# A change to a kernel

A Trainium2 kernel in Tile for eight cores. Each change is traced through the code before it is run; then its result is given, and at the end why.

## The inputs

From the reference program:

~~~python
D_MODEL = 1024
BATCH = 1
SEQ = 2048
DEPTH = 1
CTX_LEN = 256
GRID_W = 64
D_FOURIER = 512
N_FOURIER_GROUPS = 4
FOURIER_GROUP = D_FOURIER // N_FOURIER_GROUPS
D_RET = 512
N_RET_HEADS = 4
RET_HEAD_DIM = D_RET // N_RET_HEADS
D_MIX = D_FOURIER + D_RET
IN_SPLITS = (D_FOURIER, 2 * D_FOURIER, 2 * D_FOURIER + D_RET,
             2 * D_FOURIER + 2 * D_RET, 2 * D_FOURIER + 3 * D_RET)
D_IN = 2 * D_FOURIER + 4 * D_RET
RET_CHUNK = 128
ROPE_BASE = 10000.0
QK_SCALE = RET_HEAD_DIM ** -0.5
EPS = 1e-6
kernel_name = "hymba_fnet_retnet_prefix_dit_block"
_drawn_inputs = setup_float32
def setup_float32(seed: int = 0) -> dict:
    key = jax.random.key(0)
    ks = jax.random.split(key, 16)
    n = jax.random.normal
    base_gamma = 1.0 - 2.0 ** (-5.0 - np.arange(N_RET_HEADS, dtype=np.float32))
    base_logit = jnp.asarray(np.log(base_gamma / (1.0 - base_gamma)), jnp.float32)
    return {
        "x": n(ks[0], (BATCH, SEQ, D_MODEL), jnp.float32),
        "c": n(ks[1], (BATCH, D_MODEL), jnp.float32),
        "ctx": n(ks[2], (BATCH, CTX_LEN, D_MODEL), jnp.float32),
        "c_ctx": n(ks[3], (D_MODEL,), jnp.float32),
        "w_ada": n(ks[4], (DEPTH, D_MODEL, 3 * D_MODEL), jnp.float32) * (0.5 * D_MODEL ** -0.5),
        "b_ada": n(ks[5], (DEPTH, 3 * D_MODEL), jnp.float32) * 0.01,
        "g_pre": 1.0 + 0.02 * n(ks[6], (DEPTH, D_MODEL), jnp.float32),
        "g_post": 1.0 + 0.02 * n(ks[7], (DEPTH, D_MODEL), jnp.float32),
        "w_in": n(ks[8], (DEPTH, D_MODEL, D_IN), jnp.float32) * D_MODEL ** -0.5,
        "w_fourier": n(ks[9], (DEPTH, N_FOURIER_GROUPS, FOURIER_GROUP, FOURIER_GROUP), jnp.float32) * FOURIER_GROUP ** -0.5,
        "decay_logit": base_logit[None, None, :] + 0.05 * n(ks[10], (DEPTH, 2, N_RET_HEADS), jnp.float32),
        "ret_gn_gain": 1.0 + 0.02 * n(ks[11], (DEPTH, D_RET), jnp.float32),
        "w_out": n(ks[12], (DEPTH, D_MIX, D_MODEL), jnp.float32) * D_MIX ** -0.5,
    }
def setup_float32(seed=0):
    import zlib
    import numpy as np
    out = dict(_drawn_inputs(seed))
    spreads = {}
    factors = {'b_ada': 4.183, 'g_pre': 5.489, 'g_post': 8.0, 'ret_gn_gain': 8.0}
    for name, (base, spread) in spreads.items():
        noise = np.random.default_rng([zlib.crc32(name.encode()), seed]).standard_normal(out[name].shape)
        drawn = base * np.exp(spread * noise) if base else spread * noise
        out[name] = __import__('jax').numpy.asarray(drawn.astype(out[name].dtype))
    for name, factor in factors.items():
        out[name] = (out[name] * factor).astype(out[name].dtype)
    return out
def setup_inputs():
    return {k: jnp.asarray(v).astype(jnp.bfloat16) for k, v in setup_float32(0).items()}
~~~

## The kernel

This version passes the check below.

~~~python
import math
import numpy as np
import ml_dtypes
from concourse import mybir, bass
from concourse.libnrt import PhysicalAddress, get_dma_mask_from_physical, logical_to_physical_core_id
BF = mybir.dt.bfloat16
F32 = mybir.dt.float32
ACT = mybir.ActivationFunctionType
ALU = mybir.AluOpType
ENG = mybir.EngineType
GROUP = [list(range(8))]
EPS = 1e-6
DEPTH = 3
def input_shard_spec():
    ax = ("core_a", "core_b", "hbm")
    return {"w_ada": (None, None, ax), "b_ada": (None, ax), "x": (None, ax, None)}
def _consts():
    bf = ml_dtypes.bfloat16
    p = np.arange(128)
    dft = np.zeros((8, 128, 8, 2, 2, 128), np.float32)
    for r in range(8):
        for par in range(2):
            n = 128 * np.arange(8)[:, None, None] + p[None, :, None]
            ang = 2 * np.pi * ((n * (256 * r + 2 * p + par)[None, None, :]) % 2048) / 2048
            dft[r, :, :, par, 0, :] = np.cos(ang).transpose(1, 0, 2)
            dft[r, :, :, par, 1, :] = np.sin(ang).transpose(1, 0, 2)
    inv = 10000.0 ** (-np.arange(32, dtype=np.float32) / 32)
    rot = np.zeros((8, 128, 2, 2, 128), np.float32)
    for r in range(8):
        for t in range(2):
            pos = 256 * r + 128 * t + p
            ar = (pos // 64)[:, None] * inv[None, :]
            ac = (pos % 64)[:, None] * inv[None, :]
            rot[r, :, t, 0, :] = np.concatenate([np.cos(ar), np.cos(ar), np.cos(ac), np.cos(ac)], 1)
            rot[r, :, t, 1, :] = np.concatenate([-np.sin(ar), np.sin(ar), -np.sin(ac), np.sin(ac)], 1)
    a128 = 2 * np.pi * ((p[:, None] * p[None, :]) % 128) / 128
    cm = np.concatenate([np.eye(128), np.cos(a128) / 512, -np.sin(a128) / 512], 1)
    d = p[None, :] - p[:, None]
    cols = np.stack([127 - p, p, 255 - p, p, 127 - p, 128 + p], 1)
    cd = np.concatenate([np.maximum(d, 0), np.maximum(-d, 0),
                         np.broadcast_to(p + 1, (128, 128)), np.broadcast_to(128 - p, (128, 128)), cols], 1)
    return dft.reshape(8, 128, 4096).astype(bf), rot.reshape(8, 128, 512).astype(bf), np.concatenate([cm, cd], 1).astype(bf)
def kernel(tc, ins, outs):
    nc = tc.nc
    x, ctx = ins["x"][0], ins["ctx"][0]
    w_ada, b_ada = ins["w_ada"][0], ins["b_ada"][0]
    w_in, w_out = ins["w_in"][0], ins["w_out"][0]
    out = outs[0][0]
    dft_np, rot_np, cm_np = _consts()
    dft_d = nc.inline_tensor(dft_np, name="dft_tab")
    rot_d = nc.inline_tensor(rot_np, name="rot_tab")
    cm_d = nc.inline_tensor(cm_np, name="cm_tab")
    pid = nc.partition_id()
    hd = pid // 2
    with tc.sbuf_pool(name="sb", bufs=1) as sb, tc.sbuf_pool(name="wk", bufs=2) as wk, \
            tc.psum_pool(name="ps", bufs=1) as ps, \
            tc.manual_schedule(engines={ENG.PE, ENG.Activation, ENG.DVE, ENG.Pool, ENG.SP}):
        def pa(name, shape=(128, 512), dt=F32):
            return ps.tile(list(shape), dt, name=name, tag="a", bufs=4)
        def pt(name, shape, dt=BF):
            return ps.tile(list(shape), dt, name=name, tag="t", bufs=2)
        cs = sb.tile([128, 8, 2], BF, name="cs")
        cst = sb.tile([128, 2, 8], BF, name="cst")
        wa = sb.tile([128, 8, 384], BF, name="wa", tag="s1")
        cm = sb.tile([128, 384 + 518], BF, name="cm")
        vrow = sb.tile([32, 128], BF, name="vrow")
        dl = sb.tile([128, 2, 4], BF, name="dl")
        xt = sb.tile([128, 2, 1024], BF, name="xt")
        ct = sb.tile([128, 2, 1024], BF, name="ct", tag="ct")
        wpair = [sb.tile([128, 2, 8, 512], BF, name="w%d" % i, tag="w%d" % i) for i in range(3)]
        W_V, W_K, W_F, W_Q, W_FG, W_RG = (wpair[0][:, 0], wpair[0][:, 1], wpair[1][:, 0], wpair[1][:, 1],
                                          wpair[2][:, 0], wpair[2][:, 1])
        wo = sb.tile([128, 8, 1024], BF, name="wo")
        wc = sb.tile([128, 8, 192], BF, name="wc")
        dft = sb.tile([128, 8, 2, 256], BF, name="dft")
        rot = sb.tile([128, 2, 2, 128], BF, name="rot")
        wf = sb.tile([128, 4, 128], BF, name="wf")
        eps = sb.tile([128, 1], F32, name="eps")
        lnsc = sb.tile([128, 1], F32, name="lnsc")
        warm = sb.tile([128, 1], F32, name="warm")
        nc.vector.memset(vrow[:], 0.0)
        nc.vector.memset(eps[:], EPS)
        mhalf = sb.tile([128, 2], F32, name="mhalf")
        nc.vector.memset(mhalf[:], -0.5)
        nc.vector.memset(lnsc[:], -0.5 * math.log(128.0))
        nc.scalar.dma_start(out=cst[:, 0, :], in_=ins["c"][0].rearrange("(p j) -> p j", p=128))
        nc.scalar.dma_start(out=cst[:, 1, :], in_=ins["c_ctx"].rearrange("(p j) -> p j", p=128))
        nc.scalar.activation(warm[:], eps[:], ACT.Exp)
        inflight = []
        def load(o, i):
            dma = nc.sync.dma_start(out=o, in_=i)
            if len(inflight) >= DEPTH + 3:
                tc.add_manual_dep(dma.ins, inflight[-DEPTH].ins.name,
                                  mybir.DependencyInfo(mybir.DependencyClass.Sync, mybir.DependencyReason.DATA))
            inflight.append(dma)
        wav = w_ada.rearrange("(p j) n -> p j n", p=128)
        load(wa[:, 0:4], wav[:, 0:4])
        load(wa[:, 4:8], wav[:, 4:8])
        load(cm[:], cm_d[:, :])
        nc.gpsimd.dma_start(out=vrow[20:23, :], in_=b_ada.rearrange("(a f) -> a f", f=128))
        nc.gpsimd.dma_start(out=vrow[0:8, :], in_=ins["g_pre"][0].rearrange("(a f) -> a f", f=128))
        nc.gpsimd.dma_start(out=vrow[8:16, :], in_=ins["g_post"][0].rearrange("(a f) -> a f", f=128))
        nc.gpsimd.dma_start(out=vrow[16:20, :], in_=ins["ret_gn_gain"][0].rearrange("(a f) -> a f", f=128))
        nc.gpsimd.dma_start(out=dl[:].rearrange("p a b -> p (a b)"),
                            in_=ins["decay_logit"][0].rearrange("a b -> (a b)").partition_broadcast(128))
        load(xt[:], x.rearrange("(t p) d -> p t d", p=128))
        win = w_in.rearrange("(k p) n -> p k n", p=128)
        def load_w(o, col):
            for h in range(2):
                load(o[:, 4 * h:4 * h + 4], win[:, 4 * h:4 * h + 4, col:col + 512])
        load_w(W_V, 2048)
        load(rot[:].rearrange("p a b c -> p (a b c)"), rot_d[bass.ds(pid, 1)][0])
        load_w(W_K, 1536)
        load_w(W_F, 0)
        load(ct[:], ctx.rearrange("(t p) d -> p t d", p=128))
        load(wc[:, :, 0:128], win[:, :, bass.ds(hd * 128 + 1536, 128)])
        load(wc[:, :, 128:192], win[:, :, bass.ds(pid * 64 + 2048, 64)])
        load_w(W_Q, 1024)
        load_w(W_FG, 512)
        load_w(W_RG, 2560)
        load(wf[:], ins["w_fourier"][0].rearrange("g c d -> c g d"))
        for h in range(2):
            load(dft[:, 4 * h:4 * h + 4].rearrange("p a b c -> p (a b c)"), dft_d[bass.ds(pid, 1), :, 2048 * h:2048 * h + 2048][0])
        wov = w_out.rearrange("(k p) n -> p k n", p=128)
        for h in range(4):
            load(wo[:, 2 * h:2 * h + 2], wov[:, 2 * h:2 * h + 2])
        ident = cm[:, 0:128]
        D0 = 384
        csf = sb.tile([128, 2, 8], F32, name="csf")
        nc.scalar.activation(csf[:], cst[:], ACT.Exp, scale=-1.0)
        nc.vector.tensor_scalar(csf[:], csf[:], 1.0, None, ALU.add)
        nc.vector.reciprocal(csf[:], csf[:])
        nc.vector.tensor_tensor(cs[:].rearrange("p j c -> p c j"), csf[:], cst[:], ALU.mult)
        ada_ps = pa("ada_ps", (128, 3, 2))
        for j in range(8):
            for b in range(3):
                nc.tensor.matmul(ada_ps[:, b, :], wa[:, j, 128 * b:128 * b + 128], cs[:, j, :], start=j == 0 and b == 0, stop=j == 7,
                                 skip_group_check=True)
        vps = pt("vps", (128, 32))
        nc.tensor.transpose(vps[:], vrow[:], ident[0:32, 0:32])
        vc = sb.tile([128, 32], F32, name="vc")
        nc.vector.tensor_copy(vc[:], vps[:])
        ada = sb.tile([128, 3, 2], F32, name="ada")
        nc.vector.tensor_tensor(ada[:], ada_ps[:], vc[:, 20:23].unsqueeze(2).to_broadcast([128, 3, 2]), ALU.add)
        def row_stats(src, name):
            ss = sb.tile([128, 2], F32, name=name + "ss")
            xn = sb.tile([128, 2, 1024], BF, name=name + "xn", tag="xn")
            j0 = wk.tile([128, 1024], BF, name="j0", tag="junk", bufs=1)
            j1 = wk.tile([128, 1024], BF, name="j1", tag="junk2", bufs=1)
            nc.scalar.activation(j0[:], src[:, 0, :], ACT.Square, scale=1.0 / 32, accum_out=ss[:, 0:1])
            nc.vector.scalar_tensor_tensor(j1[:], src[:, 1, :], 1.0 / 1024, src[:, 1, :], ALU.mult, ALU.mult, accum_out=ss[:, 1:2])
            nc.gpsimd.tensor_scalar(ss[:], ss[:], EPS, None, ALU.add)
            nc.gpsimd.tensor_tensor(ss[:], ss[:], mhalf[:], ALU.pow)
            for t in range(2):
                nc.vector.tensor_scalar(xn[:, t, :], src[:, t, :], ss[:, t:t + 1], None, ALU.mult)
            return xn
        def flip(xn):
            tps = []
            for q in range(2):
                tp = pt("tp", (128, 4, 256))
                for i in range(4):
                    for t in range(2):
                        k = 4 * q + i
                        nc.tensor.transpose(tp[:, i, 128 * t:128 * t + 128], xn[:, t, 128 * k:128 * k + 128], ident)
                tps.append(tp)
            return tps
        def modulate(tps, which, name):
            hT = sb.tile([128, 8, 256], BF, name=name, tag=name)
            for k in range(8):
                tp = tps[k // 4][:, k % 4, :]
                if k % 2 == 0:
                    nc.vector.tensor_scalar(hT[:, k, :], tp, smul[:, k, which:which + 1], sadd[:, k, which:which + 1],
                                            ALU.mult, ALU.add)
                else:
                    nc.scalar.activation(hT[:, k, :], tp, ACT.Identity, bias=sadd[:, k, which:which + 1],
                                         scale=smul[:, k, which:which + 1])
            return hT
        xn = row_stats(xt, "x")
        adall = sb.tile([128, 8, 6], F32, name="adall")
        with tc.collective(replica_groups=GROUP, shared_outs=[adall[:]], sems=1) as cc:
            inc = cc.remote_dma_broadcast_einops(adall[:], ada[:].rearrange("p a b -> p (a b)"), remote_sem=cc.sems[0],
                                                 repeat="R p f -> S p R f")
            cc.wait_inc(cc.sems[0], inc, acquire=[adall[:]])
        tps = flip(xn)
        lg = sb.tile([128, 2, 4], F32, name="lg")
        lt = sb.tile([128, 2, 4], F32, name="lt")
        nc.vector.tensor_scalar(lg[:], dl[:], 0.0, None, ALU.min)
        nc.vector.tensor_scalar(lt[:], dl[:], 0.0, None, ALU.max)
        nc.vector.tensor_tensor(lt[:], lg[:], lt[:], ALU.subtract)
        nc.scalar.activation(lt[:], lt[:], ACT.Exp)
        nc.scalar.activation(lt[:], lt[:], ACT.Ln, bias=1.0)
        nc.vector.tensor_tensor(lg[:], lg[:], lt[:], ALU.subtract)
        kd = sb.tile([128, 2, 4], F32, name="kd")
        nc.vector.tensor_tensor(kd[:], lg[:], cm[:, D0 + 512:D0 + 514].unsqueeze(2).to_broadcast([128, 2, 4]), ALU.mult)
        nc.scalar.activation(kd[:], kd[:], ACT.Exp)
        av = adall[:].rearrange("p r (b c) -> p (r b) c", c=2)
        smul = sb.tile([128, 8, 2], F32, name="smul")
        sadd = sb.tile([128, 8, 2], F32, name="sadd")
        nc.vector.scalar_tensor_tensor(smul[:], av[:, 8:16, :], 1.0, vc[:, 0:8].unsqueeze(2).to_broadcast([128, 8, 2]),
                                       ALU.add, ALU.mult)
        nc.vector.tensor_copy(sadd[:], av[:, 0:8, :])
        gcol = sb.tile([128, 8], BF, name="gcol")
        hT = modulate(tps, 0, "hT")
        nc.vector.tensor_tensor(gcol[:], av[:, 16:24, 0], vc[:, 8:16], ALU.mult)
        own = sb.tile([128, 2], F32, name="own")
        nc.gpsimd.tensor_copy(own[:].unsqueeze(2), lg[:, :, bass.ds(hd, 1)])
        marg = sb.tile([128, 3, 4, 128], F32, name="marg", tag="s2")
        mtmp = sb.tile([128, 4, 128], F32, name="mtmp")
        def bh(col):
            return cm[:, D0 + col:D0 + col + 128].unsqueeze(1).to_broadcast([128, 4, 128])
        def lb(d):
            return lg[:, d, :].unsqueeze(2).to_broadcast([128, 4, 128])
        nc.gpsimd.tensor_tensor(marg[:, 0], bh(0), lb(0), ALU.mult)
        nc.gpsimd.tensor_tensor(mtmp[:], bh(128), lb(1), ALU.mult)
        nc.gpsimd.tensor_tensor(marg[:, 0], marg[:, 0], mtmp[:], ALU.add)
        nc.gpsimd.tensor_tensor(marg[:, 1], bh(256), lb(0), ALU.mult)
        nc.gpsimd.tensor_tensor(marg[:, 2], bh(384), lb(1), ALU.mult)
        def project(w, t, name):
            pp = pa(name)
            for k in range(8):
                nc.tensor.matmul(pp[:], hT[:, k, 128 * t:128 * t + 128], w[:, k, :], start=k == 0, stop=k == 7)
            return pp
        vb = sb.tile([128, 2, 512], BF, name="vb")
        vs = sb.tile([128, 2, 4, 2, 2, 64], BF, name="vs")
        for t in range(2):
            vp = project(W_V, t, "vp")
            nc.scalar.copy(vb[:, t, :], vp[:])
            for d in range(2):
                nc.vector.tensor_tensor(vs[:, t, :, :, d, :], vb[:, t, :].rearrange("p (h e c) -> p h e c", h=4, e=2),
                                        kd[:, d, :].unsqueeze(2).unsqueeze(3).to_broadcast([128, 4, 2, 64]), ALU.mult)
        def rotary(w, t, r):
            qp = project(w, t, "qp")
            qb = wk.tile([128, 512], BF, name="qb", tag="qb")
            nc.scalar.copy(qb[:], qp[:])
            t1 = wk.tile([128, 512], BF, name="t1", tag="t1")
            t2 = wk.tile([128, 512], BF, name="t2", tag="t2")
            nc.vector.tensor_tensor(t1[:].rearrange("p (h d) -> p h d", h=4), qb[:].rearrange("p (h d) -> p h d", h=4),
                                    rot[:, t, 0, :].unsqueeze(1).to_broadcast([128, 4, 128]), ALU.mult)
            tv = t2[:].rearrange("p (h a s i) -> p h a s i", h=4, a=2, s=2)
            qv = qb[:].rearrange("p (h a s i) -> p h a s i", h=4, a=2, s=2)
            sv = rot[:, t, 1, :].rearrange("p (a s i) -> p a s i", a=2, s=2)
            for s in range(2):
                nc.vector.tensor_tensor(tv[:, :, :, s, :], qv[:, :, :, 1 - s, :],
                                        sv[:, :, s, :].unsqueeze(1).to_broadcast([128, 4, 2, 32]), ALU.mult)
            nc.vector.tensor_tensor(r[:, t, :], t1[:], t2[:], ALU.add)
        kr = sb.tile([128, 2, 512], BF, name="kr")
        for t in range(2):
            rotary(W_K, t, kr)
        f = sb.tile([128, 2, 512], BF, name="f")
        sb1 = sb.tile([128, 8, 2, 128], BF, name="sb1", tag="sbx")
        fp = project(W_F, 0, "fp")
        nc.scalar.copy(f[:, 0, :], fp[:])
        for t in range(2):
            for hp in range(2):
                sp = pa("sp", (128, 2, 256))
                for i in range(2):
                    h = 2 * hp + i
                    nc.tensor.matmul(sp[:, i, :], kr[:, t, 128 * h:128 * h + 128],
                                     vs[:, t, h].rearrange("p a b c -> p (a b c)"), start=True, stop=True)
                dst = sb1[:, 4 * hp:4 * hp + 4, t, :]
                srcv = sp[:].rearrange("p i (e c) -> p (i e) c", e=2)
                if hp == 0:
                    nc.scalar.copy(dst, srcv)
                else:
                    nc.vector.tensor_copy(dst, srcv)
        cn = row_stats(ct, "c")
        rb1 = sb.tile([128, 8, 2, 128], BF, name="rb1", tag="rbx")
        with tc.collective(replica_groups=GROUP, shared_outs=[rb1[:]], sems=1) as cc:
            inc = cc.remote_dma_broadcast_einops(rb1[:].rearrange("p r a b -> p r (a b)"), sb1[:].rearrange("p r a b -> p r (a b)"),
                                                 remote_sem=cc.sems[0], rearrange="R p S f -> S p R f")
            cc.wait_inc(cc.sems[0], inc, acquire=[rb1[:]])
        fp = project(W_F, 1, "fp")
        nc.scalar.copy(f[:, 1, :], fp[:])
        fe = sb.tile([128, 8, 2, 512], BF, name="fe")
        with tc.collective(replica_groups=GROUP, shared_outs=[fe[:]], sems=1) as cc:
            inc = cc.remote_dma_broadcast_einops(fe[:].rearrange("p r a b -> p r (a b)"), f[:].rearrange("p a b -> p (a b)"),
                                                 remote_sem=cc.sems[0], repeat="R p f -> S p R f")
            cc.wait_inc(cc.sems[0], inc, acquire=[fe[:]])
        kdc = sb.tile([128, 2, 2], F32, name="kdc")
        nc.vector.tensor_tensor(kdc[:], cm[:, D0 + 514:D0 + 518].rearrange("p (a b) -> p a b", a=2),
                                own[:].unsqueeze(1).to_broadcast([128, 2, 2]), ALU.mult)
        nc.scalar.activation(kdc[:], kdc[:], ACT.Exp)
        gam = sb.tile([128, 2], F32, name="gam")
        nc.scalar.activation(gam[:], own[:], ACT.Exp, scale=128.0)
        a1 = sb.tile([128, 2, 64, 16], F32, name="a1")
        c1 = sb.tile([128, 2, 64, 16], F32, name="c1", tag="s2")
        for d in range(2):
            nc.gpsimd.tensor_copy(a1[:, d].rearrange("p e c -> p (e c)"), gam[:, d:d + 1].to_broadcast([128, 1024]))
        nc.gpsimd.memset(a1[:, 0, :, 0], 0.0)
        nc.gpsimd.memset(a1[:, 1, :, 15], 0.0)
        ctps = flip(cn)
        hcT = modulate(ctps, 1, "hcT")
        kvc = sb.tile([128, 2, 256], BF, name="kvc")
        for t in range(2):
            cp = pa("cp", (128, 192))
            for k in range(8):
                nc.tensor.matmul(cp[:], hcT[:, k, 128 * t:128 * t + 128], wc[:, k, :], start=k == 0, stop=k == 7)
            nc.scalar.copy(kvc[:, t, 0:128], cp[:, 0:128])
            nc.vector.tensor_tensor(kvc[:, t, 128:256].rearrange("p (d e) -> p d e", d=2),
                                    cp[:, 128:192].unsqueeze(1).to_broadcast([128, 2, 64]),
                                    kdc[:, t, :].unsqueeze(2).to_broadcast([128, 2, 64]), ALU.mult)
        dec = sb.tile([128, 3, 4, 128], BF, name="dec")
        nc.scalar.activation(dec[:], marg[:], ACT.Exp, bias=lnsc[:])
        qr = sb.tile([128, 2, 512], BF, name="qr")
        rotary(W_Q, 0, qr)
        stp = pa("stp", (128, 2, 64))
        for t in range(2):
            nc.tensor.matmul(stp[:].rearrange("p d e -> p (d e)"), kvc[:, t, 0:128], kvc[:, t, 128:256], start=t == 0, stop=t == 1)
        sb2 = sb.tile([128, 16, 2, 64], BF, name="sb2", tag="sbx")
        so = sb.tile([128, 2, 64, 16], BF, name="so", tag="s1")
        r1 = rb1[:].rearrange("p r t (d e) -> p d e (r t)", d=2)
        nc.vector.tensor_copy(c1[:, 0, :, 0], stp[:, 0, :])
        nc.vector.tensor_copy(c1[:, 1, :, 15], stp[:, 1, :])
        nc.scalar.copy(c1[:, 0, :, 1:16], r1[:, 0, :, 0:15])
        nc.gpsimd.tensor_copy(c1[:, 1, :, 0:15], r1[:, 1, :, 1:16])
        fl = [[q[:, d].rearrange("p e c -> p (e c)") for q in (so, a1, c1)] for d in range(2)]
        nc.vector.tensor_tensor_scan(*fl[0], 0.0, ALU.mult, ALU.add)
        nc.vector.tensor_tensor_scan(*[q[:, ::-1] for q in fl[1]], 0.0, ALU.mult, ALU.add)
        nc.scalar.copy(sb2[:, :, 0, :].rearrange("p c e -> p e c"), so[:, 0])
        nc.gpsimd.tensor_copy(sb2[:, :, 1, :].rearrange("p c e -> p e c"), so[:, 1])
        rb2 = sb.tile([128, 8, 2, 128], BF, name="rb2", tag="rbx")
        with tc.collective(replica_groups=GROUP, shared_outs=[rb2[:]], sems=1) as cc:
            inc = cc.remote_dma_broadcast_einops(rb2[:].rearrange("p r a b -> p r (a b)"),
                                                 sb2[:].rearrange("p (r t) d e -> p r (t d e)", t=2),
                                                 remote_sem=cc.sems[0], rearrange="R p S f -> S p R f")
            cc.wait_inc(cc.sems[0], inc, acquire=[rb2[:]])
        rotary(W_Q, 1, qr)
        gtab = sb.tile([128, 1024], BF, name="gtab")
        for i in range(2):
            gt = pa("gt")
            for j in range(4):
                k = 4 * i + j
                nc.tensor.matmul(gt[:, 128 * j:128 * j + 128], gcol[:, k:k + 1].to_broadcast([128, 128]), ident, start=True, stop=True)
            nc.scalar.copy(gtab[:, 512 * i:512 * i + 512], gt[:])
        qT = sb.tile([128, 2, 3, 4, 128], BF, name="qT")
        kT = sb.tile([128, 2, 4, 128], BF, name="kT")
        for t in range(2):
            kp = pt("kp", (128, 4, 128))
            for h in range(4):
                nc.tensor.transpose(kp[:, h, :], kr[:, t, 128 * h:128 * h + 128], ident)
            nc.scalar.copy(kT[:, t], kp[:])
        sg = sb.tile([128, 8, 256], BF, name="sg")
        def gate(half, w):
            for m in range(2):
                gp = pa("gp", (128, 2, 256))
                for i in range(2):
                    c = 128 * (2 * m + i)
                    for k in range(8):
                        nc.tensor.matmul(gp[:, i, :], w[:, k, c:c + 128], hT[:, k, :], start=k == 0, stop=k == 7)
                b = 4 * half + 2 * m
                nc.scalar.activation(sg[:, b:b + 2, :], gp[:], ACT.Silu)
                if half == 1:
                    for i in range(2):
                        nc.vector.tensor_scalar(sg[:, b + i, :], sg[:, b + i, :], vc[:, 16 + 2 * m + i:17 + 2 * m + i], None, ALU.mult)
        gate(0, W_FG)
        for t in range(2):
            kp = pt("kp", (128, 4, 128))
            for h in range(4):
                nc.tensor.transpose(kp[:, h, :], qr[:, t, 128 * h:128 * h + 128], ident)
            nc.scalar.copy(qT[:, t, 0], kp[:])
            for d in range(2):
                nc.vector.tensor_tensor(qT[:, t, 1 + d], qT[:, t, 0], dec[:, 1 + d], ALU.mult)
        gate(1, W_RG)
        sT = sb.tile([128, 2, 4, 128], BF, name="sT")
        for t in range(2):
            scp = pa("scp", (128, 4, 128))
            for h in range(4):
                nc.tensor.matmul(scp[:, h, :], kT[:, t, h, :], qT[:, t, 0, h, :], start=True, stop=True)
            nc.vector.tensor_tensor(sT[:, t], scp[:], dec[:, 0], ALU.mult)
        fs = sb.tile([128, 2, 8, 512], BF, name="fs", tag="w0")
        fa = fe[:, 0:4].rearrange("p r t c -> p (r t) c")
        fb = fe[:, 4:8].rearrange("p r t c -> p (r t) c")
        nc.vector.tensor_tensor(fs[:, 0], fa, fb, ALU.add)
        nc.gpsimd.tensor_tensor(fs[:, 1, 0:4], fa[:, 0:4], fb[:, 0:4], ALU.subtract)
        nc.vector.tensor_tensor(fs[:, 1, 4:8], fa[:, 4:8], fb[:, 4:8], ALU.subtract)
        zT = sb.tile([128, 8, 256], BF, name="zT", tag="hcT")
        ab = sb.tile([128, 2, 4, 128], BF, name="ab")
        for i in range(2):
            abp = pa("abp")
            nc.tensor.matmul(abp[:], cm[:, 128 + 128 * i:256 + 128 * i], wf[:].rearrange("p g d -> p (g d)"), start=True, stop=True)
            nc.scalar.copy(ab[:, i].rearrange("p g d -> p (g d)"), abp[:])
        pcs = {}
        def fourier(g):
            eo = pa("eo", (128, 2, 2, 128))
            for par in range(2):
                for T in range(8):
                    nc.tensor.matmul(eo[:, par].rearrange("p c l -> p (c l)"), fs[:, par, T, 128 * g:128 * g + 128], dft[:, T, par, :],
                                     start=T == 0, stop=T == 7)
            pc = wk.tile([128, 2, 2, 128], BF, name="pc", tag="pc")
            nc.scalar.copy(pc[:].rearrange("p c a l -> p a c l"), eo[:])
            pcs[g] = pc
        def fourier_out(g):
            pc = pcs[g]
            yp = pa("yp", (128, 2, 128))
            for i in range(2):
                nc.tensor.matmul(yp[:].rearrange("p a l -> p (a l)"), ab[:, i, g, :], pc[:, i].rearrange("p a l -> p (a l)"), start=i == 0, stop=i == 1)
            nc.vector.tensor_tensor(zT[:, g, :].rearrange("p (l a) -> p a l", a=2), yp[:],
                                    sg[:, g, :].rearrange("p (l a) -> p a l", a=2), ALU.mult)
        ons = {}
        def ret_out(t):
            op = pa("op", (128, 4, 128))
            for h in range(4):
                nc.tensor.matmul(op[:, h, :], sT[:, t, h, :], vb[:, t, 128 * h:128 * h + 128], start=True, stop=False)
                for d in range(2):
                    nc.tensor.matmul(op[:, h, :].rearrange("p (a b) -> p a b", a=2), qT[:, t, 1 + d, h, :],
                                     rb2[:, 2 * h:2 * h + 2, t, 64 * d:64 * d + 64], start=False, stop=d == 1)
            st = wk.tile([128, 4, 6], F32, name="st", tag="st")
            mv = wk.tile([128, 4, 2], F32, name="mv", tag="mv")
            for h in range(4):
                nc.vector.bn_stats(st[:, h, :], op[:, h, :])
                nc.vector.bn_aggr(mv[:, h, :], st[:, h, :])
            rs = wk.tile([128, 4], F32, name="rs", tag="rs")
            nc.scalar.activation(rs[:], mv[:, :, 1], ACT.Sqrt, bias=eps[:])
            nc.vector.reciprocal(rs[:], rs[:])
            on = wk.tile([128, 4, 128], BF, name="on", tag="on")
            for h in range(4):
                nc.vector.tensor_scalar(on[:, h, :], op[:, h, :], mv[:, h, 0:1], rs[:, h:h + 1], ALU.subtract, ALU.mult)
            ons[t] = on
        def ret_flip(t):
            otp = pt("otp", (128, 4, 128))
            for h in range(4):
                nc.tensor.transpose(otp[:, h, :], ons[t][:, h, :], ident)
            nc.vector.tensor_tensor(zT[:, 4:8, 128 * t:128 * t + 128], otp[:], sg[:, 4:8, 128 * t:128 * t + 128], ALU.mult)
        fourier(0)
        fourier(1)
        fourier_out(0)
        ret_out(0)
        fourier(2)
        fourier_out(1)
        ret_out(1)
        fourier(3)
        fourier_out(2)
        ret_flip(0)
        ret_flip(1)
        fourier_out(3)
        o = sb.tile([128, 2, 1024], BF, name="o", tag="ct")
        oe = [sb.tile([128, 8, 1024], BF, name="oe%d" % i, tag="w%d" % i) for i in range(2)]
        for t in range(2):
            yps = ps.tile([128, 2, 512], F32, name="yps", tag="y", bufs=1)
            for i in range(2):
                for k in range(8):
                    nc.tensor.matmul(yps[:, i, :], zT[:, k, 128 * t:128 * t + 128], wo[:, k, 512 * i:512 * i + 512],
                                     start=k == 0, stop=k == 7)
            ms = wk.tile([128, 2], F32, name="ms", tag="ms")
            junk = wk.tile([128, 1024], BF, name="junk", tag="junk", bufs=1)
            yt = sb.tile([128, 2, 512], F32, name="yt", tag="s2")
            for i in range(2):
                nc.scalar.activation(junk[:, 512 * i:512 * i + 512], yps[:, i, :], ACT.Square, scale=1.0 / 32, accum_out=ms[:, i:i + 1])
                nc.vector.tensor_tensor(yt[:, i], yps[:, i, :], gtab[:, 512 * i:512 * i + 512], ALU.mult)
            nc.vector.tensor_tensor(ms[:, 0:1], ms[:, 0:1], ms[:, 1:2], ALU.add)
            nc.scalar.activation(ms[:, 0:1], ms[:, 0:1], ACT.Sqrt, bias=eps[:])
            nc.vector.reciprocal(ms[:, 0:1], ms[:, 0:1])
            nc.vector.scalar_tensor_tensor(o[:, t, :], yt[:].rearrange("p a b -> p (a b)"), ms[:, 0:1], xt[:, t, :], ALU.mult, ALU.add)
            with tc.collective(replica_groups=GROUP, shared_outs=[oe[t][:]], sems=1, alternate_barrier_sems=True) as cc:
                for arm in tc.SwitchCoreId([ENG.Pool, ENG.SP]):
                    r = arm.logical % 8
                    ph0 = logical_to_physical_core_id(arm.logical - r, arm.node_id_4, trn_type="TRN2")
                    pa0 = PhysicalAddress.from_phys(ph0)
                    mask = get_dma_mask_from_physical(arm.pa.phys, ph0)
                    cc.remote_dma(oe[t][:, r, :], o[:, t, :], remote_sem=cc.sems[0], pid=pa0.pnc, routing_id=pa0.rid,
                                  dma_engine_mask=mask)
                    if r == 0:
                        cc.wait_inc(cc.sems[0], 16 * 4 + 8 * 4, acquire=[oe[t][:]])
                        for q in range(8):
                            row = 256 * q + 128 * t
                            nc.sync.dma_start(out=out[row:row + 128, :], in_=oe[t][:, q, :])
~~~

## The check

Each version is built for the chip and then run in the instruction-level simulator with its race detector on. The run must end, and the outputs must be finite and agree with the reference within bounds. A version can fail by a data race, a semaphore race, a deadlock, NaN or inf, wrong values, a read of memory that it has not written, or a refusal by the build. The simulator fills memory that was never written with NaN and refuses most reads of bytes that still belong to an earlier tile. Tile gives a tile its slot at its first write; tiles of one tag take their slots in the order in which the code first writes them, while other ready work may be reordered; a deadlock over slots is found when the kernel is built.

## Change 1, to the kernel above

~~~diff
--- before.py
+++ after.py
@@ -1,3 +1,4 @@
+import contextlib
 import math
 import numpy as np
 import ml_dtypes
@@ -50,8 +51,6 @@
     dft_d = nc.inline_tensor(dft_np, name="dft_tab")
     rot_d = nc.inline_tensor(rot_np, name="rot_tab")
     cm_d = nc.inline_tensor(cm_np, name="cm_tab")
-    pid = nc.partition_id()
-    hd = pid // 2
     with tc.sbuf_pool(name="sb", bufs=1) as sb, tc.sbuf_pool(name="wk", bufs=2) as wk, \
             tc.psum_pool(name="ps", bufs=1) as ps, \
             tc.manual_schedule(engines={ENG.PE, ENG.Activation, ENG.DVE, ENG.Pool, ENG.SP}):
@@ -78,22 +77,40 @@
         eps = sb.tile([128, 1], F32, name="eps")
         lnsc = sb.tile([128, 1], F32, name="lnsc")
         warm = sb.tile([128, 1], F32, name="warm")
+        adall = sb.tile([128, 8, 6], F32, name="adall")
+        rb1 = sb.tile([128, 8, 2, 128], BF, name="rb1")
+        rb2 = sb.tile([128, 8, 2, 128], BF, name="rb2")
+        fe = sb.tile([128, 8, 2, 512], BF, name="fe")
+        idt = sb.tile([128, 128], BF, name="idt")
+        zz = sb.tile([128, 512], BF, name="zz")
+        mhalf = sb.tile([128, 2], F32, name="mhalf")
+        stack = contextlib.ExitStack()
+        ccx = stack.enter_context(tc.collective(replica_groups=GROUP, shared_outs=[adall[:], rb1[:], fe[:], rb2[:]], sems=4))
+        nc.vector.memset(zz[:], 0.0)
         nc.vector.memset(vrow[:], 0.0)
         nc.vector.memset(eps[:], EPS)
-        mhalf = sb.tile([128, 2], F32, name="mhalf")
         nc.vector.memset(mhalf[:], -0.5)
         nc.vector.memset(lnsc[:], -0.5 * math.log(128.0))
         nc.scalar.dma_start(out=cst[:, 0, :], in_=ins["c"][0].rearrange("(p j) -> p j", p=128))
         nc.scalar.dma_start(out=cst[:, 1, :], in_=ins["c_ctx"].rearrange("(p j) -> p j", p=128))
         nc.scalar.activation(warm[:], eps[:], ACT.Exp)
         inflight = []
-        def load(o, i):
+        regs = {}
+        def load(o, i, after=None):
             dma = nc.sync.dma_start(out=o, in_=i)
-            if len(inflight) >= DEPTH + 3:
-                tc.add_manual_dep(dma.ins, inflight[-DEPTH].ins.name,
-                                  mybir.DependencyInfo(mybir.DependencyClass.Sync, mybir.DependencyReason.DATA))
+            deps = []
+            if len(inflight) >= DEPTH + 6:
+                deps.append(inflight[-DEPTH].ins.name)
+            if after is not None:
+                deps.append(after.ins.name)
+            for d in deps:
+                tc.add_manual_dep(dma.ins, d, mybir.DependencyInfo(mybir.DependencyClass.Sync, mybir.DependencyReason.DATA))
             inflight.append(dma)
         wav = w_ada.rearrange("(p j) n -> p j n", p=128)
+        xv = x.rearrange("(t p) d -> p t d", p=128)
+        for t in range(2):
+            load(xt[:, t], xv[:, t])
+        load(idt[:], cm_d[:, 0:128])
         load(wa[:, 0:4], wav[:, 0:4])
         load(wa[:, 4:8], wav[:, 4:8])
         load(cm[:], cm_d[:, :])
@@ -101,47 +118,46 @@
         nc.gpsimd.dma_start(out=vrow[0:8, :], in_=ins["g_pre"][0].rearrange("(a f) -> a f", f=128))
         nc.gpsimd.dma_start(out=vrow[8:16, :], in_=ins["g_post"][0].rearrange("(a f) -> a f", f=128))
         nc.gpsimd.dma_start(out=vrow[16:20, :], in_=ins["ret_gn_gain"][0].rearrange("(a f) -> a f", f=128))
-        nc.gpsimd.dma_start(out=dl[:].rearrange("p a b -> p (a b)"),
-                            in_=ins["decay_logit"][0].rearrange("a b -> (a b)").partition_broadcast(128))
-        load(xt[:], x.rearrange("(t p) d -> p t d", p=128))
+        nc.gpsimd.dma_start(out=dl[:].rearrange("p a b -> p (a b)"), in_=ins["decay_logit"][0].rearrange("a b -> (a b)").partition_broadcast(128))
+        gpid = nc.gpsimd.partition_id()
+        ghd = gpid // 2
         win = w_in.rearrange("(k p) n -> p k n", p=128)
-        def load_w(o, col):
+        def load_w(o, col, after=None, halves=(0, 1)):
+            for h in halves:
+                load(o[:, 4 * h:4 * h + 4], win[:, 4 * h:4 * h + 4, col:col + 512], after if h == 0 or len(halves) == 1 else None)
+        load_w(W_V, 2048, halves=(0,))
+        def loads_a(ada_done):
+            load_w(W_V, 2048, ada_done, halves=(1,))
+            pid = nc.sync.partition_id()
+            regs["pid"], hd = pid, pid // 2
+            load(rot[:].rearrange("p a b c -> p (a b c)"), rot_d[bass.ds(pid, 1)][0])
+            load_w(W_K, 1536)
+            load_w(W_F, 0)
+            load(ct[:], ctx.rearrange("(t p) d -> p t d", p=128))
+            load(wc[:, :, 0:128], win[:, :, bass.ds(hd * 128 + 1536, 128)])
+            load(wc[:, :, 128:192], win[:, :, bass.ds(pid * 64 + 2048, 64)])
+        def loads_b(states_done):
+            load_w(W_Q, 1024, states_done)
+        def loads_c(f_done):
+            load_w(W_FG, 512, f_done)
+            load_w(W_RG, 2560)
+            load(wf[:], ins["w_fourier"][0].rearrange("g c d -> c g d"))
             for h in range(2):
-                load(o[:, 4 * h:4 * h + 4], win[:, 4 * h:4 * h + 4, col:col + 512])
-        load_w(W_V, 2048)
-        load(rot[:].rearrange("p a b c -> p (a b c)"), rot_d[bass.ds(pid, 1)][0])
-        load_w(W_K, 1536)
-        load_w(W_F, 0)
-        load(ct[:], ctx.rearrange("(t p) d -> p t d", p=128))
-        load(wc[:, :, 0:128], win[:, :, bass.ds(hd * 128 + 1536, 128)])
-        load(wc[:, :, 128:192], win[:, :, bass.ds(pid * 64 + 2048, 64)])
-        load_w(W_Q, 1024)
-        load_w(W_FG, 512)
-        load_w(W_RG, 2560)
-        load(wf[:], ins["w_fourier"][0].rearrange("g c d -> c g d"))
-        for h in range(2):
-            load(dft[:, 4 * h:4 * h + 4].rearrange("p a b c -> p (a b c)"), dft_d[bass.ds(pid, 1), :, 2048 * h:2048 * h + 2048][0])
-        wov = w_out.rearrange("(k p) n -> p k n", p=128)
-        for h in range(4):
-            load(wo[:, 2 * h:2 * h + 2], wov[:, 2 * h:2 * h + 2])
-        ident = cm[:, 0:128]
+                load(dft[:, 4 * h:4 * h + 4].rearrange("p a b c -> p (a b c)"), dft_d[bass.ds(regs["pid"], 1), :, 2048 * h:2048 * h + 2048][0])
+            wov = w_out.rearrange("(k p) n -> p k n", p=128)
+            for h in range(4):
+                load(wo[:, 2 * h:2 * h + 2], wov[:, 2 * h:2 * h + 2])
+        def filler(n):
+            fl = ps.tile([128, 512], F32, name="fl", tag="y", bufs=2)
+            for _ in range(n):
+                nc.tensor.matmul(fl[:], zz[:, 0:128], zz[:], start=True, stop=True)
+        ident = idt[:]
         D0 = 384
         csf = sb.tile([128, 2, 8], F32, name="csf")
         nc.scalar.activation(csf[:], cst[:], ACT.Exp, scale=-1.0)
         nc.vector.tensor_scalar(csf[:], csf[:], 1.0, None, ALU.add)
         nc.vector.reciprocal(csf[:], csf[:])
         nc.vector.tensor_tensor(cs[:].rearrange("p j c -> p c j"), csf[:], cst[:], ALU.mult)
-        ada_ps = pa("ada_ps", (128, 3, 2))
-        for j in range(8):
-            for b in range(3):
-                nc.tensor.matmul(ada_ps[:, b, :], wa[:, j, 128 * b:128 * b + 128], cs[:, j, :], start=j == 0 and b == 0, stop=j == 7,
-                                 skip_group_check=True)
-        vps = pt("vps", (128, 32))
-        nc.tensor.transpose(vps[:], vrow[:], ident[0:32, 0:32])
-        vc = sb.tile([128, 32], F32, name="vc")
-        nc.vector.tensor_copy(vc[:], vps[:])
-        ada = sb.tile([128, 3, 2], F32, name="ada")
-        nc.vector.tensor_tensor(ada[:], ada_ps[:], vc[:, 20:23].unsqueeze(2).to_broadcast([128, 3, 2]), ALU.add)
         def row_stats(src, name):
             ss = sb.tile([128, 2], F32, name=name + "ss")
             xn = sb.tile([128, 2, 1024], BF, name=name + "xn", tag="xn")
@@ -175,24 +191,36 @@
                     nc.scalar.activation(hT[:, k, :], tp, ACT.Identity, bias=sadd[:, k, which:which + 1],
                                          scale=smul[:, k, which:which + 1])
             return hT
+        filler(8)
         xn = row_stats(xt, "x")
-        adall = sb.tile([128, 8, 6], F32, name="adall")
-        with tc.collective(replica_groups=GROUP, shared_outs=[adall[:]], sems=1) as cc:
-            inc = cc.remote_dma_broadcast_einops(adall[:], ada[:].rearrange("p a b -> p (a b)"), remote_sem=cc.sems[0],
-                                                 repeat="R p f -> S p R f")
-            cc.wait_inc(cc.sems[0], inc, acquire=[adall[:]])
         tps = flip(xn)
         lg = sb.tile([128, 2, 4], F32, name="lg")
         lt = sb.tile([128, 2, 4], F32, name="lt")
+        kd = sb.tile([128, 2, 4], F32, name="kd")
         nc.vector.tensor_scalar(lg[:], dl[:], 0.0, None, ALU.min)
         nc.vector.tensor_scalar(lt[:], dl[:], 0.0, None, ALU.max)
         nc.vector.tensor_tensor(lt[:], lg[:], lt[:], ALU.subtract)
         nc.scalar.activation(lt[:], lt[:], ACT.Exp)
         nc.scalar.activation(lt[:], lt[:], ACT.Ln, bias=1.0)
+        ada_ps = pa("ada_ps", (128, 3, 2))
+        for j in range(8):
+            for b in range(3):
+                nc.tensor.matmul(ada_ps[:, b, :], wa[:, j, 128 * b:128 * b + 128], cs[:, j, :], start=j == 0 and b == 0, stop=j == 7,
+                                 skip_group_check=True)
+        vps = pa("vps", (128, 32), BF)
+        nc.tensor.transpose(vps[:], vrow[:], ident[0:32, 0:32])
+        vc = sb.tile([128, 32], F32, name="vc")
+        nc.vector.tensor_copy(vc[:], vps[:])
+        ada = sb.tile([128, 3, 2], F32, name="ada")
+        ada_done = nc.vector.tensor_tensor(ada[:], ada_ps[:], vc[:, 20:23].unsqueeze(2).to_broadcast([128, 3, 2]), ALU.add)
         nc.vector.tensor_tensor(lg[:], lg[:], lt[:], ALU.subtract)
-        kd = sb.tile([128, 2, 4], F32, name="kd")
         nc.vector.tensor_tensor(kd[:], lg[:], cm[:, D0 + 512:D0 + 514].unsqueeze(2).to_broadcast([128, 2, 4]), ALU.mult)
         nc.scalar.activation(kd[:], kd[:], ACT.Exp)
+        loads_a(ada_done)
+        inc = ccx.remote_dma_broadcast_einops(adall[:], ada[:].rearrange("p a b -> p (a b)"), remote_sem=ccx.sems[0],
+                                              repeat="R p f -> S p R f")
+        ccx.wait_inc(ccx.sems[0], inc, acquire=[adall[:]])
+        filler(6)
         av = adall[:].rearrange("p r (b c) -> p (r b) c", c=2)
         smul = sb.tile([128, 8, 2], F32, name="smul")
         sadd = sb.tile([128, 8, 2], F32, name="sadd")
@@ -203,7 +231,7 @@
         hT = modulate(tps, 0, "hT")
         nc.vector.tensor_tensor(gcol[:], av[:, 16:24, 0], vc[:, 8:16], ALU.mult)
         own = sb.tile([128, 2], F32, name="own")
-        nc.gpsimd.tensor_copy(own[:].unsqueeze(2), lg[:, :, bass.ds(hd, 1)])
+        nc.gpsimd.tensor_copy(own[:].unsqueeze(2), lg[:, :, bass.ds(ghd, 1)])
         marg = sb.tile([128, 3, 4, 128], F32, name="marg", tag="s2")
         mtmp = sb.tile([128, 4, 128], F32, name="mtmp")
         def bh(col):
@@ -222,9 +250,13 @@
             return pp
         vb = sb.tile([128, 2, 512], BF, name="vb")
         vs = sb.tile([128, 2, 4, 2, 2, 64], BF, name="vs")
-        for t in range(2):
-            vp = project(W_V, t, "vp")
-            nc.scalar.copy(vb[:, t, :], vp[:])
+        vps = [pa("vp") for t in range(2)]
+        for hf in range(2):
+            for t in range(2):
+                for k in range(4 * hf, 4 * hf + 4):
+                    nc.tensor.matmul(vps[t][:], hT[:, k, 128 * t:128 * t + 128], W_V[:, k, :], start=k == 0, stop=k == 7)
+        for t in range(2):
+            nc.scalar.copy(vb[:, t, :], vps[t][:])
             for d in range(2):
                 nc.vector.tensor_tensor(vs[:, t, :, :, d, :], vb[:, t, :].rearrange("p (h e c) -> p h e c", h=4, e=2),
                                         kd[:, d, :].unsqueeze(2).unsqueeze(3).to_broadcast([128, 4, 2, 64]), ALU.mult)
@@ -244,10 +276,11 @@
                                         sv[:, :, s, :].unsqueeze(1).to_broadcast([128, 4, 2, 32]), ALU.mult)
             nc.vector.tensor_tensor(r[:, t, :], t1[:], t2[:], ALU.add)
         kr = sb.tile([128, 2, 512], BF, name="kr")
-        for t in range(2):
-            rotary(W_K, t, kr)
+        rotary(W_K, 0, kr)
+        rotary(W_K, 1, kr)
         f = sb.tile([128, 2, 512], BF, name="f")
         sb1 = sb.tile([128, 8, 2, 128], BF, name="sb1", tag="sbx")
+        cn = row_stats(ct, "c")
         fp = project(W_F, 0, "fp")
         nc.scalar.copy(f[:, 0, :], fp[:])
         for t in range(2):
@@ -262,20 +295,17 @@
                 if hp == 0:
                     nc.scalar.copy(dst, srcv)
                 else:
-                    nc.vector.tensor_copy(dst, srcv)
-        cn = row_stats(ct, "c")
-        rb1 = sb.tile([128, 8, 2, 128], BF, name="rb1", tag="rbx")
-        with tc.collective(replica_groups=GROUP, shared_outs=[rb1[:]], sems=1) as cc:
-            inc = cc.remote_dma_broadcast_einops(rb1[:].rearrange("p r a b -> p r (a b)"), sb1[:].rearrange("p r a b -> p r (a b)"),
-                                                 remote_sem=cc.sems[0], rearrange="R p S f -> S p R f")
-            cc.wait_inc(cc.sems[0], inc, acquire=[rb1[:]])
+                    states_done = nc.vector.tensor_copy(dst, srcv)
+        loads_b(states_done)
         fp = project(W_F, 1, "fp")
-        nc.scalar.copy(f[:, 1, :], fp[:])
-        fe = sb.tile([128, 8, 2, 512], BF, name="fe")
-        with tc.collective(replica_groups=GROUP, shared_outs=[fe[:]], sems=1) as cc:
-            inc = cc.remote_dma_broadcast_einops(fe[:].rearrange("p r a b -> p r (a b)"), f[:].rearrange("p a b -> p (a b)"),
-                                                 remote_sem=cc.sems[0], repeat="R p f -> S p R f")
-            cc.wait_inc(cc.sems[0], inc, acquire=[fe[:]])
+        f_done = nc.scalar.copy(f[:, 1, :], fp[:])
+        loads_c(f_done)
+        inc = ccx.remote_dma_broadcast_einops(rb1[:].rearrange("p r a b -> p r (a b)"), sb1[:].rearrange("p r a b -> p r (a b)"),
+                                              remote_sem=ccx.sems[1], rearrange="R p S f -> S p R f")
+        inc2 = ccx.remote_dma_broadcast_einops(fe[:].rearrange("p r a b -> p r (a b)"), f[:].rearrange("p a b -> p (a b)"),
+                                               remote_sem=ccx.sems[2], repeat="R p f -> S p R f")
+        ccx.wait_inc(ccx.sems[1], inc, acquire=[rb1[:]])
+        ctps = flip(cn)
         kdc = sb.tile([128, 2, 2], F32, name="kdc")
         nc.vector.tensor_tensor(kdc[:], cm[:, D0 + 514:D0 + 518].rearrange("p (a b) -> p a b", a=2),
                                 own[:].unsqueeze(1).to_broadcast([128, 2, 2]), ALU.mult)
@@ -288,7 +318,6 @@
             nc.gpsimd.tensor_copy(a1[:, d].rearrange("p e c -> p (e c)"), gam[:, d:d + 1].to_broadcast([128, 1024]))
         nc.gpsimd.memset(a1[:, 0, :, 0], 0.0)
         nc.gpsimd.memset(a1[:, 1, :, 15], 0.0)
-        ctps = flip(cn)
         hcT = modulate(ctps, 1, "hcT")
         kvc = sb.tile([128, 2, 256], BF, name="kvc")
         for t in range(2):
@@ -318,12 +347,12 @@
         nc.vector.tensor_tensor_scan(*[q[:, ::-1] for q in fl[1]], 0.0, ALU.mult, ALU.add)
         nc.scalar.copy(sb2[:, :, 0, :].rearrange("p c e -> p e c"), so[:, 0])
         nc.gpsimd.tensor_copy(sb2[:, :, 1, :].rearrange("p c e -> p e c"), so[:, 1])
-        rb2 = sb.tile([128, 8, 2, 128], BF, name="rb2", tag="rbx")
-        with tc.collective(replica_groups=GROUP, shared_outs=[rb2[:]], sems=1) as cc:
-            inc = cc.remote_dma_broadcast_einops(rb2[:].rearrange("p r a b -> p r (a b)"),
-                                                 sb2[:].rearrange("p (r t) d e -> p r (t d e)", t=2),
-                                                 remote_sem=cc.sems[0], rearrange="R p S f -> S p R f")
-            cc.wait_inc(cc.sems[0], inc, acquire=[rb2[:]])
+        inc = ccx.remote_dma_broadcast_einops(rb2[:].rearrange("p r a b -> p r (a b)"),
+                                              sb2[:].rearrange("p (r t) d e -> p r (t d e)", t=2),
+                                              remote_sem=ccx.sems[3], rearrange="R p S f -> S p R f")
+        ccx.wait_inc(ccx.sems[2], inc2, acquire=[fe[:]])
+        ccx.wait_inc(ccx.sems[3], inc, acquire=[rb2[:]])
+        stack.close()
         rotary(W_Q, 1, qr)
         gtab = sb.tile([128, 1024], BF, name="gtab")
         for i in range(2):
@@ -421,46 +450,46 @@
             for h in range(4):
                 nc.tensor.transpose(otp[:, h, :], ons[t][:, h, :], ident)
             nc.vector.tensor_tensor(zT[:, 4:8, 128 * t:128 * t + 128], otp[:], sg[:, 4:8, 128 * t:128 * t + 128], ALU.mult)
+        ret_out(0)
         fourier(0)
+        ret_out(1)
         fourier(1)
         fourier_out(0)
-        ret_out(0)
+        ret_flip(0)
         fourier(2)
         fourier_out(1)
-        ret_out(1)
+        ret_flip(1)
         fourier(3)
         fourier_out(2)
-        ret_flip(0)
-        ret_flip(1)
         fourier_out(3)
         o = sb.tile([128, 2, 1024], BF, name="o", tag="ct")
         oe = [sb.tile([128, 8, 1024], BF, name="oe%d" % i, tag="w%d" % i) for i in range(2)]
         for t in range(2):
-            yps = ps.tile([128, 2, 512], F32, name="yps", tag="y", bufs=1)
-            for i in range(2):
-                for k in range(8):
-                    nc.tensor.matmul(yps[:, i, :], zT[:, k, 128 * t:128 * t + 128], wo[:, k, 512 * i:512 * i + 512],
-                                     start=k == 0, stop=k == 7)
             ms = wk.tile([128, 2], F32, name="ms", tag="ms")
             junk = wk.tile([128, 1024], BF, name="junk", tag="junk", bufs=1)
             yt = sb.tile([128, 2, 512], F32, name="yt", tag="s2")
             for i in range(2):
-                nc.scalar.activation(junk[:, 512 * i:512 * i + 512], yps[:, i, :], ACT.Square, scale=1.0 / 32, accum_out=ms[:, i:i + 1])
-                nc.vector.tensor_tensor(yt[:, i], yps[:, i, :], gtab[:, 512 * i:512 * i + 512], ALU.mult)
+                yps = pa("yps")
+                for j, k in enumerate((4, 5, 6, 7, 0, 1, 2, 3)):
+                    nc.tensor.matmul(yps[:], zT[:, k, 128 * t:128 * t + 128], wo[:, k, 512 * i:512 * i + 512],
+                                     start=j == 0, stop=j == 7)
+                nc.scalar.activation(junk[:, 512 * i:512 * i + 512], yps[:], ACT.Square, scale=1.0 / 32, accum_out=ms[:, i:i + 1])
+                nc.vector.tensor_tensor(yt[:, i], yps[:], gtab[:, 512 * i:512 * i + 512], ALU.mult)
             nc.vector.tensor_tensor(ms[:, 0:1], ms[:, 0:1], ms[:, 1:2], ALU.add)
             nc.scalar.activation(ms[:, 0:1], ms[:, 0:1], ACT.Sqrt, bias=eps[:])
             nc.vector.reciprocal(ms[:, 0:1], ms[:, 0:1])
             nc.vector.scalar_tensor_tensor(o[:, t, :], yt[:].rearrange("p a b -> p (a b)"), ms[:, 0:1], xt[:, t, :], ALU.mult, ALU.add)
-            with tc.collective(replica_groups=GROUP, shared_outs=[oe[t][:]], sems=1, alternate_barrier_sems=True) as cc:
+            with tc.collective(replica_groups=GROUP, shared_outs=[oe[t][:]], sems=8, alternate_barrier_sems=True) as cc:
                 for arm in tc.SwitchCoreId([ENG.Pool, ENG.SP]):
                     r = arm.logical % 8
-                    ph0 = logical_to_physical_core_id(arm.logical - r, arm.node_id_4, trn_type="TRN2")
-                    pa0 = PhysicalAddress.from_phys(ph0)
-                    mask = get_dma_mask_from_physical(arm.pa.phys, ph0)
-                    cc.remote_dma(oe[t][:, r, :], o[:, t, :], remote_sem=cc.sems[0], pid=pa0.pnc, routing_id=pa0.rid,
+                    def core(q):
+                        return logical_to_physical_core_id(arm.logical - r + q, arm.node_id_4, trn_type="TRN2")
+                    pa0 = PhysicalAddress.from_phys(core(0))
+                    mask = get_dma_mask_from_physical(arm.pa.phys, core(0))
+                    cc.remote_dma(oe[t][:, r, :], o[:, t, :], remote_sem=cc.sems[r], pid=pa0.pnc, routing_id=pa0.rid,
                                   dma_engine_mask=mask)
                     if r == 0:
-                        cc.wait_inc(cc.sems[0], 16 * 4 + 8 * 4, acquire=[oe[t][:]])
-                        for q in range(8):
+                        for q in (0, 1, 2, 4, 5, 3, 6, 7):
+                            cc.wait_inc(cc.sems[q], bin(get_dma_mask_from_physical(core(q), core(0))).count("1"), acquire=[oe[t][:, q, :]])
                             row = 256 * q + 128 * t
                             nc.sync.dma_start(out=out[row:row + 128, :], in_=oe[t][:, q, :])
~~~

### Trace

1. The diff in its order.
 - The global `pid`/`hd` go. `gpid`/`ghd` come from `nc.gpsimd`, `regs["pid"]` from `nc.sync`.
 - `adall`, `rb1`, `rb2`, `fe` are made at the top; `rb1`/`rb2` lose tag "rbx". `idt`, `zz` are new. One collective `ccx` with four semaphores opens.
 - `load` gains `after` and a throttle from the tenth load. Loads split into `loads_a`, `loads_b`, `loads_c`.
 - `filler` writes PSUM tag "y", now `bufs=2`, one bank each. `ident` becomes `idt`.
 - The ada matmuls and `vps` move behind `flip(xn)`; `vps` moves to tag "a".
 - The W_V projection runs in k halves over two banks. `row_stats(ct)` and `flip(cn)` move up.
 - Three mid-kernel broadcasts use `ccx.sems[1..3]`, and `stack.close()` ends the collective.
 - The tail calls are reordered. `yps` becomes one tag "a" bank per half. The output gather uses eight semaphores.

2. PSUM. Tag "a" is 4 banks, tag "t" is 2 × (4·256·2 = 2048 bytes) = 2 banks, and "y" is 2 × 2048 bytes = 2 banks. The total is 8 of 8, as it was with the old two-bank `yps`.

3. SBUF, in bytes per partition, rounded to 32.
 - First tiles: cs, cst 64; s1 6144; cm 1824; vrow 256; dl 32; xt, ct 8192; w0–w2 49152; wo 16384; wc 3072; dft 8192; rot, wf 2048; four small 128. Sum 95488.
 - adall 192, rb1+rb2 8192, fe 16384, idt 256, zz 1024: 121536.
 - csf through own, with xn and hT: 8768, giving 130304. s2 and mtmp 10240: 140544. vb, vs, kr, f, sbx 14336: 154880. kdc, gam, a1, hcT 12352: 167232.
 - kvc, dec, qr, gtab 8192: 175424. qT, kT, sg, sT, ab 16384: 191808.
 - wk: junk and junk2 4096, qb/t1/t2 6144, pc 2048, on 2048, st/mv/rs/ms 384: 14720. Total 206528.
 The Trainium skill's SBUF page gives about 208 KiB usable. It fits with about 6,300 to spare.

4. Does `vps` meet a slot cycle? `tps = flip(xn)` holds both "t" slots until `modulate`, which needs `adall`, which needs `vc`, which needs `vps`. On tag "t" that would be a cycle. The line is `vps = pa("vps", (128, 32), BF)`, so it takes an "a" slot: ada_ps, vps, vp, vp fill the four. The fifth, qp of W_K, needs one of them free: `vps` is read by the copy into `vc` and `ada_ps` by the add that makes `ada_done`, both long before in DVE order. The list that rebinds `vps` comes after `vc` is copied.

5. Do the gated loads close a cycle? Ungated: xt0, xt1, idt, wa0, wa1, cm, W_V half 0 (seven). The eighth, W_V half 1, waits for `ada_done`. That add needs wa (loads 4, 5), cs (scalar DMAs), vrow (gpsimd DMAs), idt and the PE work after `flip(xn)`, which needs xt. None sits behind load 8 on SP. The tenth load, W_K half 0, waits for the third back, W_V half 0, already issued.
 `loads_b` waits for the last `states_done`, a DVE copy of `sp`. It needs kr (rot, W_K) and vs (W_V), all in `loads_a`. Ahead of it on DVE is the ct row statistic, and `ct` is also in `loads_a`. `loads_c` waits for `f_done`, which needs W_F from `loads_a`. W_Q's first reader, `rotary(W_Q, 0, qr)`, comes later in every queue. No cycle.

6. Who writes each new name? `zz` has a memset; `idt` is loaded from `cm_d[:, 0:128]`, the identity columns; `cm` is still loaded for columns 128 onward. `hd` is local to `loads_a`; `regs["pid"]` is set there before `loads_c`. `ghd` indexes a gpsimd copy. `kd` reads the finished `lg`. `fl` is written by start/stop matmuls and never read; repeated writes come from one engine in order.

7. W_V interleaving: trips hf=0 issue t=0 k=0..3, then t=1 k=0..3; hf=1 issues k=4..7 for each. The start at k=0 of t=1 falls in another bank. The Trainium skill's PSUM page limits the clear to the bank of the output, so the sum of t=0 survives. `ada_ps` still starts only at j=0, b=0, and its other columns overwrite on clear bits.

8. One entry barrier now serves four receives. May a fast core write into bytes that a slow core still uses? adall, rb1, fe, rb2 each have their own tag and are named in `shared_outs`, so no earlier tile lives there. On core 3, for example, an early fe arrival lands only in `fe` and counts only on `sems[2]`. Each semaphore carries one broadcast and one `wait_inc` with that broadcast's own count (`inc`, `inc2`). `inc` is rebound only after its earlier waits on sems[0] and sems[1]. No increment can stand in for another.

9. The riskiest reuse is sb1 to sb2 on tag "sbx". The receive wait on rb1 does not by itself show that a core's own sends finished reading sb1. Formerly a second barrier lay between. The first sb2 write is `nc.scalar.copy(sb2[:, :, 0, :]...)`, a new tile of the same tag, and Tile makes it wait for sb1's release, which depends on all accessors of sb1, the broadcast among them. How the remote send reports completion is not printed; as a tracked access of `sb1` it closes. `ada` and `f` are not overwritten.

10. Waits removed with the old collectives: consumers of adall, rb1, fe, rb2 keep `acquire` waits. The fe wait precedes `fs`, and rb2's precedes `ret_out`. The rb1 wait follows both sends, so a core waiting for peers has already sent its own share.

11. `row_stats(ct)` moved: tag "xn" takes cn after the flip's transposes of xn; junk goes j0 (x), j0 (c), then the tail. `flip(cn)` takes "t" slots after `modulate(tps...)`. Both orders match the code's first writes.

12. Tail: the calls are ret_out(0), fourier(0), ret_out(1), fourier(1), fourier_out(0). `pc` has two slots: pc2 waits for pc0, consumed in fourier_out(0), which precedes fourier(2); pc3 likewise for pc1. The `on` slots are two for two. ret_flip(0) follows ret_out(0), so `ons[0]` exists. zT blocks 0–7 are all written before the `yps` matmuls. Order 4,5,6,7,0,1,2,3 starts at j=0 and stops at j=7, all eight k once. Both halves' readers finish with an "a" bank before reuse.

13. The gather: sender r increments `sems[r]` on core 0, with the mask from core(r) to core(0). The wait takes that mask's bit count. The old constant 16·4 + 8·4 = 96 over eight senders agrees with four counts of 16 and four of 8 if each engine posts one. Each semaphore has one sender, so a full count means that sender's slice landed. q runs 0,1,2,4,5,3,6,7: all eight slices, each acquired before its output DMA. `core` is called inside its own arm, so r is right.

14. Weighing: every suspicion closed. The riskiest new access is sb2's overwrite of sb1 without a barrier between, closed by the shared tag's release; next is the per-sender count, closed by using the sender's own mask. What remains is unprinted collective behaviour with a long-open context. The forecast is that the version should pass.

Verdict before the run: it passes the check (chance of passing: 77 in 100).

### Result

The version passed the check.

## Why change 1 passed

A near version deadlocked:

~~~text
concourse.bass_interp.DeadlockException: Deadlock detected!
Tile vps_232 (needed by I-233, InstMatmult from kernel.py::212) is waiting for a slot of tag 't' of pool 'ps' (bufs=2); all of that tag's slots are held by tp_180, tp_189.
If the tiles on a line above must be live at the same time, raise bufs= for their tag or give some of them another tag.
Core 0, ins I-235, InstTensorCopy from kernel.py::214 deadlocked waiting for instruction I-233, InstMatmult from kernel.py::212 to complete in instruction I-235
Core 0, ins I-237, InstTensorTensor from kernel.py::216 deadlocked waiting for instruction I-235, InstTensorCopy from kernel.py::214 to complete in instruction I-237
[cut]
~~~

From that version to this one:

~~~diff
--- before.py
+++ after.py
@@ -203,5 +203,4 @@
         nc.scalar.activation(lt[:], lt[:], ACT.Exp)
         nc.scalar.activation(lt[:], lt[:], ACT.Ln, bias=1.0)
-        nc.vector.tensor_tensor(lg[:], lg[:], lt[:], ALU.subtract)
         ada_ps = pa("ada_ps", (128, 3, 2))
         for j in range(8):
@@ -209,5 +208,5 @@
                 nc.tensor.matmul(ada_ps[:, b, :], wa[:, j, 128 * b:128 * b + 128], cs[:, j, :], start=j == 0 and b == 0, stop=j == 7,
                                  skip_group_check=True)
-        vps = pt("vps", (128, 32))
+        vps = pa("vps", (128, 32), BF)
         nc.tensor.transpose(vps[:], vrow[:], ident[0:32, 0:32])
         vc = sb.tile([128, 32], F32, name="vc")
@@ -215,4 +214,5 @@
         ada = sb.tile([128, 3, 2], F32, name="ada")
         ada_done = nc.vector.tensor_tensor(ada[:], ada_ps[:], vc[:, 20:23].unsqueeze(2).to_broadcast([128, 3, 2]), ALU.add)
+        nc.vector.tensor_tensor(lg[:], lg[:], lt[:], ALU.subtract)
         nc.vector.tensor_tensor(kd[:], lg[:], cm[:, D0 + 512:D0 + 514].unsqueeze(2).to_broadcast([128, 2, 4]), ALU.mult)
         nc.scalar.activation(kd[:], kd[:], ACT.Exp)
~~~

The place most easily broken is the modulation transpose `vps` after `flip(xn)`. `flip` allocates two tiles with `pt("tp", (128, 4, 256))`, both slots of tag "t". Their readers are in `modulate(tps, 0, "hT")`, which needs `smul` and `sadd`, hence `adall`. The `wait_inc` holds no engine by itself, but later reads of `adall` wait for the count that the broadcasts of `ada` add. `ada` reads `vc`, copied from `vps`.

In the near version `vps` was `pt("vps", (128, 32))`. The message says it waits for a slot of tag 't' (bufs=2), "all of that tag's slots are held by tp_180, tp_189". I-235, the copy into `vc`, waits for I-233, and I-237, the `ada` add, waits for I-235. That closes the ring: the slots free only after the modulation, which needs this add.

`pa("vps", (128, 32), BF)` takes one of four "a" slots, where only `ada_ps` was allocated before it. The first kernel kept "t" safe by writing `vps` before `flip(xn)`.

The rule comes from the message and the code: a tile must not need a slot whose holders are released only by work depending on that tile. The same edit moves the `lg` subtraction behind the `ada` add; the message does not tie it to the deadlock, and no run of a version with only one of the two edits is shown.

On a chip. No chip run of this version is shown, and a pass in the simulator leaves that open.

The trace in hindsight. The forecast was right. Step 4 decided it, naming the ring the near version hit.

In step 3, qT is 6144, kT 2048, sg 4096, sT 2048 and ab 2048, which make 16384. In the 8768, csf 64, xn 4096 and hT 4096 leave 512 for eleven small tiles of 32 to 128 bytes: the two row statistics, `lg`, `lt`, `kd`, `vc`, `ada`, `smul`, `sadd`, `gcol` and `own`. The total of 206528 can be recounted from the printed shapes.

Step 1 says that `load` gains a throttle; it already had one from the seventh load, and the change moves it to the tenth. Step 5 says that W_V is all in `loads_a`; only its second half is. The first half is the seventh load, which is ungated, so the conclusion stands.

Step 8 stands, its counts included. Step 9 rests on unprinted send tracking, settled for the simulator only.

To carry over. When a PSUM transpose is moved behind tiles that stay live across an exchange, check whether its tag's slots are all held by tiles whose readers need that exchange's result.
